# A change to a kernel

A Trainium2 kernel in raw Bass. Each change is traced through the code before it is run; then its result is given, and at the end why.

## The inputs

From the reference program:

~~~python
D_MODEL = 1024
BATCH = 1
SEQ = 2048
DEPTH = 2
CTX_LEN = 256
GRID_W = 64
N_MIXERS = 2
HGRN_HEADS = 8
HGRN_HEAD_DIM = D_MODEL // HGRN_HEADS
HGRN_WIDTH = HGRN_HEADS * HGRN_HEAD_DIM
CHUNK = 64
POOL_WINDOWS = (2, 4, 8, 16)
POOL_WIDTH = D_MODEL
POOL_GROUPS = len(POOL_WINDOWS)
POOL_GROUP_DIM = POOL_WIDTH // POOL_GROUPS
N_HGRN_LAYERS = (DEPTH + 1) // 2
N_POOL_LAYERS = DEPTH // 2
EPS = 1e-6
kernel_name = 'hybrid_hgrn2_pool_prefix_dit'
_drawn_inputs = setup_inputs
def setup_inputs(seed: int = 0) -> dict:
    key = jax.random.key(seed)
    ks = jax.random.split(key, 18)
    d, e, g = D_MODEL, HGRN_WIDTH, POOL_GROUP_DIM
    n = jax.random.normal
    return {
        'x': n(ks[0], (BATCH, SEQ, d), jnp.float32),
        'c': n(ks[1], (BATCH, d), jnp.float32),
        'ctx': n(ks[2], (BATCH, CTX_LEN, d), jnp.float32),
        'c_ctx': n(ks[3], (d,), jnp.float32),
        'ada_w': n(ks[4], (DEPTH, d, 3 * d), jnp.float32) * (0.5 * d ** -0.5),
        'ada_b': n(ks[5], (DEPTH, 3 * d), jnp.float32) * 0.02,
        'norm_w': 1.0 + 0.05 * n(ks[6], (DEPTH, d), jnp.float32),
        'hgrn_w_in': n(ks[7], (N_HGRN_LAYERS, d, 5 * e), jnp.float32) * d ** -0.5,
        'hgrn_lb_logits': 0.1 * n(ks[8], (N_HGRN_LAYERS, 2, e), jnp.float32),
        'hgrn_gnorm_w': 1.0 + 0.05 * n(ks[9], (N_HGRN_LAYERS, e), jnp.float32),
        'hgrn_w_out': n(ks[10], (N_HGRN_LAYERS, e, d), jnp.float32) * e ** -0.5,
        'pool_w_in': n(ks[11], (N_POOL_LAYERS, d, 2 * POOL_WIDTH), jnp.float32) * d ** -0.5,
        'pool_w_grp': n(ks[12], (N_POOL_LAYERS, POOL_GROUPS, g, g), jnp.float32) * g ** -0.5,
        'pool_scale': 1.0 + 0.05 * n(ks[13], (N_POOL_LAYERS, POOL_WIDTH), jnp.float32),
        'pool_w_out': n(ks[14], (N_POOL_LAYERS, POOL_WIDTH, d), jnp.float32) * POOL_WIDTH ** -0.5,
        'final_norm_w': 1.0 + 0.05 * n(ks[15], (d,), jnp.float32),
    }
def setup_inputs(seed=0):
    import zlib
    import numpy as np
    out = dict(_drawn_inputs(seed))
    spreads = {}
    factors = {'ctx': 8.0,
     'c_ctx': 8.0,
     'norm_w': 3.191,
     'hgrn_lb_logits': 8.0,
     'hgrn_gnorm_w': 5.732,
     'pool_scale': 6.186}
    for name, (base, spread) in spreads.items():
        noise = np.random.default_rng([zlib.crc32(name.encode()), seed]).standard_normal(out[name].shape)
        drawn = base * np.exp(spread * noise) if base else spread * noise
        out[name] = __import__('jax').numpy.asarray(drawn.astype(out[name].dtype))
    for name, factor in factors.items():
        out[name] = (out[name] * factor).astype(out[name].dtype)
    return out
~~~

## The kernel

This version passes the check below. Parts that the changes do not touch are left out, as marked.

~~~python
import concourse.bass as bass
from concourse import mybir
from contextlib import ExitStack
FP32 = mybir.dt.float32
FP32R = mybir.dt.float32r
BF16 = mybir.dt.bfloat16
U8 = mybir.dt.uint8
ALU = mybir.AluOpType
ACT = mybir.ActivationFunctionType
P = 128
D = 1024
KT = D // P
SEQ = 2048
CTX = 256
NCOL = CTX + SEQ
BLK = 512
NBLK = SEQ // BLK
HEADS = 8
CHUNK = 64
GRID_W = 64
WINDOWS = (2, 4, 8, 16)
EPS = 1e-6
CLAMP = 2.0 ** 60
R_ADAB, R_NORM, R_GN, R_LB, R_PS, R_C, R_CC, R_ALL = 0, 48, 64, 72, 88, 96, 104, 112
GROUPS = ([("v", "c")] + [("v", b) for b in range(NBLK)] + [("q", b) for b in range(NBLK)]
# ... lines 26 to 28 left out
NG = len(GROUPS)
SLICES = ["v", "q", "f", "b", "z"]
W_COL = {"f": 0, "b": 1, "v": 2, "q": 3, "z": 4}
NS = len(SLICES)
NHALF = 2 * NS
F0 = 9
X0 = 5
NV = 5
NX = NG - X0
NF = 10
NA = 8
LAST_OF = {k: max(i for i, g in enumerate(GROUPS) if g[0] == k) for k in SLICES}
assert NG == 23 and NX == 18
NLATE = 16
LCOL = 4 * D // NLATE
L0 = 2
def width(blk):
    return CTX if blk == "c" else BLK
def first_col(blk):
    return 0 if blk == "c" else CTX + blk * BLK
def chain_steps(fi):
    return sum(4 if i in (0, 5) else 8 for i in range(fi + 1))
NCHAIN = chain_steps(NF - 1)
def lat(fi):
    return None if fi in (0, 5) else (fi - 1 if fi < 5 else fi - 2)
CUTS = {0: [(0, 3), (0, 4)], 5: [(0, 5), (0, 6)], 9: [(0, 7), (0, 8)],
        14: [(0, 9), (1, 0)], 19: [(1, 1), (1, 2)]}
RING = 5
def hybrid_kernel(nc, x, ctx, ada_w, ada_late, vecs, w_in, w_out, pool_w_in, pool_w_grp, pool_w_out,
                  final_w, ident_in, mask_in, inv_in, out):
    x1_d = nc.dram_tensor("x1_scratch", (SEQ, D), FP32, kind="Internal").ap()
    gt_d = nc.dram_tensor("gated_scratch", (D, SEQ), FP32, kind="Internal").ap()
    gy_d = nc.dram_tensor("pooled_scratch", (D, SEQ), FP32, kind="Internal").ap()
    gate_d = nc.dram_tensor("gate_scratch", (32, P), FP32, kind="Internal").ap()
    es = ExitStack()
    with es:
        base0 = (nc.sbuf_base + 31) // 32 * 32
        top = nc.sbuf_usable_end
        cursor = [base0]
        def place(name, shape, dt):
            size = 4
            if dt == BF16:
                size = 2
            if dt == U8:
                size = 1
            n = size
            for s in shape[1:]:
                n *= s
            t = nc.alloc_sbuf_tensor_at(name, shape, dt, offset=cursor[0])
            cursor[0] += (n + 31) // 32 * 32
            assert cursor[0] <= top, (name, cursor[0], top)
            return t
        def sem(name):
            return es.enter_context(nc.semaphore(name))
        bank = [es.enter_context(nc.psum_tensor(f"bank{i}", [P, BLK], FP32)) for i in range(8)]
        PJ0, PJ1, TB, AB, U0, U1, OB, MB = range(8)
        MROW = (U0, OB, MB, PJ1)
        ident = place("ident", [P, P], FP32)
        mask = place("mask", [P, 2, P], U8)
        vcol = place("vcol", [P, R_ALL], FP32)
        eps = place("eps", [P, 1], FP32)
        zero_col = place("zero_col", [P, 1], FP32)
        gmul = place("gmul", [P, 3, KT], FP32)
        gadd = place("gadd", [P, 3, KT], FP32)
        head_tab = place("head_tab", [P, HEADS, 6], FP32)
        hv = place("hv", [P, 5], FP32)
        hg = place("hg", [P, 1], FP32)
        ssq = place("ssq", [P, 3, 18], FP32)
        rstd = place("rstd", [P, 3, 18], FP32)
        late = place("late", [P, 4 * KT], FP32)
        reset = place("reset", [P, BLK], BF16)
        held = cursor[0]
        h_hi = place("h_hi", [P, KT, NCOL], FP32R)
        h_lo = place("h_lo", [P, KT, NCOL], BF16)
        after_h = cursor[0]
        w_hi = place("w_hi", [P, RING, 4, P], FP32R)
        w_lo = place("w_lo", [P, RING, 4, P], FP32R)
        w_bf = place("w_bf", [P, RING, 4, P], BF16)
        w_raw = place("w_raw", [P, 2, 4, P], FP32)
        v_tok = place("v_tok", [P, 18, P], FP32)
        kp_at = cursor[0]
        kp = place("kp", [P, 2, BLK], FP32)
        start_at = cursor[0]
        q_t = place("q_t", [P, NBLK, BLK], FP32)
        o_t = place("o_t", [P, NBLK, BLK], FP32)
        xa = place("xa", [P, 2, BLK], FP32)
        xb = place("xb", [P, 2, BLK], FP32)
        qp = place("qp", [P, 2, BLK], FP32)
# ... lines 117 to 129 left out
        cursor[0] = late_at
        grow = place("grow", [4 * KT, P], FP32)
        cursor[0] = kp_at
        v_t = place("v_t", [P, BLK], FP32)
        cursor[0] = start_at
# ... lines 135 to 142 left out
        lbt = place("lbt", [P, 5, 16], FP32)
        assert cursor[0] <= start_end
        cursor[0] = hf0_at
        maskf = place("maskf", [P, 2, P], FP32)
        cursor[0] = held
# ... lines 148 to 152 left out
        cursor[0] = held
# ... lines 154 to 168 left out
        cursor[0] = held
        wo_raw0 = place("wo_raw0", [P, KT, NCOL], FP32)[:, :, CTX + 2 * BLK:CTX + 4 * BLK]
        cursor[0] = hf1_at
        fwb = place("fwb", [P, D], FP32)
        cursor[0] = held
# ... lines 174 to 177 left out
        cursor[0] = w_at
        wo_raw1a = place("wo_raw1a", [P, 4, D], FP32)
        wo_hi, wo_lo = (wo_hi0, wo_hi1), (wo_lo0, wo_lo1)
        def wo_raw(layer, k):
            if layer == 0:
                return wo_raw0[:, k, :]
            return wo_raw1a[:, k, :] if k < 4 else wo_raw1b[:, k - 4, :]
        def slot0(n):
            return hf1_at + (n + 1) * 2 * D * 4
        cursor[0] = w_at
        py = place("py", [P, 2, 2, NBLK, BLK], FP32)
# ... lines 189 to 191 left out
        cursor[0] = w_at + 13 * D * 4
# ... lines 193 to 196 left out
        cursor[0] = slot0(0)
# ... lines 198 to 205 left out
        dd = place("dd", [P, 2, 8, 80], FP32)
        def pw(which, m):
            a, b = {"hi": (pw_hi_a, pw_hi_b), "lo": (pw_lo_a, pw_lo_b), "bf": (pw_bf_a, pw_bf_b)}[which]
            return a[:, m, :, :] if m < 2 else b[:, m - 2, :, :]
        s = {}
        for n in """const_in vec_in set_pe set_act set_dve mod_done ahi_ready alo_ready mrow_act mrow_dve tr_done
                    hf_ready h_ready w_cut w_part proj_done proj_read v_tr v_ready clamped ln1p sg_ready f_ready
                    k_ready lf_ready scanned centred e1_ready e_ready gates_x small x_done kt_tr kt_ready a_done
                    a_masked u_done w_step q2_ready o_done o_read sq_ready o_tr rs_ln rs_ready og_mul og_ready
                    late_mm late_sum late_tr late_row gate_out gate_in late_in ohi_ready olo_ready obf_ready
                    obf0_ready yg_ready wo_cut wo_ready y_done x1_ready nrm_act xn_ready tr1_done hf1_ready
                    h1_ready pw_cut pw_part pl_chain p_ready y_mm y_read pclamped pln1p psg_ready gy_ready inv_in
                    fw_in zero_done fin_act head_vec c1_chain xn0 gy_mul0 h1_hi_ready cv_ready qp_ready h_mod""".split():
# ... lines 219 to 223 left out
        block = es.enter_context(nc.Block())
        def need(e, name, per, h, c):
            v = h * per + c
            if not isinstance(v, int) or v > 0:
                e.wait_ge(s[name], v)
        def heads(e, body):
            body(0, True, False)
            with e.Fori(1, HEADS - 1) as h:
                body(h, False, False)
            body(HEADS - 1, False, True)
        NT0 = NCOL // P
        NTL = SEQ // P
        GT0 = [(0, 2)] + [(2 + 4 * b, 4) for b in range(NBLK)]
        def load_x0(sp, t):
            if t >= 8:
                g = next(i for i, (a, n) in enumerate(GT0) if a <= t - 8 < a + n)
                sp.wait_ge(s["tr_done"], KT * (g + 1))
            src = ctx[t * P:(t + 1) * P, :] if t < 2 else x[(t - 2) * P:(t - 1) * P, :]
            sp.dma_start(xt0[:, t % 8, :], src).then_inc(s[f"x_in{t % 8}"], 16)
        def tile_of(i):
            return 4 * (NBLK - 1 - i // 4) + i % 4
        def bf_ready(e, layer, i):
            if i == 0:
                e.wait_ge(s["obf0_ready"], layer + 1)
            else:
                e.wait_ge(s["obf_ready"], (NTL - 1) * layer + i)
        def load_gated(sp, layer, i):
# ... lines 251 to 254 left out
            if i % 4 == 0:
                b = t // 4
                if layer == 0:
                    sp.wait_ge(s[f"og_out{b}"], 16 * HEADS)
                else:
                    for par in range(2):
# ... lines 261 to 277 left out
        def store_out(sp, i):
            sp.wait_ge(s["fin_act"], i + 1)
            t = tile_of(i)
            sp.dma_start(out[t * P:(t + 1) * P, :], xr[:, i % 3, :]).then_inc(s[f"out_done{i % 3}"], 16)
        def ppool_free(act, g, n):
            act.wait_ge(s["p_ready"], 1 + g * 8 + max(n - 1, 0))
        def gy_free(act, g, n):
            if n >= 2:
                act.wait_ge(s["gy_ready"], g * 8 + n - 1)
        rms_n = [0]
        def rms(act, src, junk, row, t):
            act.activation(junk, src, ACT.Square, accum_out=ssq[:, row, t:t + 1]).then_inc(s["nrm_act"], 1)
            rms_n[0] += 1
            act.wait_ge(s["nrm_act"], rms_n[0])
            act.activation(rstd[:, row, t:t + 1], ssq[:, row, t:t + 1], ACT.Ln, scale=1.0 / D,
                           bias=eps[:, 0:1]).then_inc(s["nrm_act"], 1)
            rms_n[0] += 1
            act.wait_ge(s["nrm_act"], rms_n[0])
            act.activation(rstd[:, row, t:t + 1], rstd[:, row, t:t + 1], ACT.Exp, scale=-0.5
                           ).then_inc(s["nrm_act"], 1)
            rms_n[0] += 1
        def token_stats(act, t):
            act.wait_ge(s[f"x_in{t % 8}"], 16 * (t // 8 + 1))
            rms(act, xt0[:, t % 8, :], junk0[:, :], 0, t)
        def modulate_first(act, g):
            w = GT0[g][1] * P
            for k in range(KT):
                n = KT * g + k
                act.wait_ge(s["tr_done"], n + 1)
                if n >= 2:
                    act.wait_ge(s["hf_ready"], n - 1)
                row = 1 if g == 0 else 0
                act.activation(hf0[:, n % 2, 0:w], bank[(AB, U1)[n % 2]][:, 0:w], ACT.Identity,
                               scale=gmul[:, row, k:k + 1], bias=gadd[:, row, k:k + 1]).then_inc(s["h_mod"], 1)
                if k % 2 and g + 1 < len(GT0):
                    token_stats(act, GT0[g + 1][0] + k // 2)
        @block.sync
        def _(sp):
            sp.dma_start(vrow[:, :], vecs).then_inc(s["vec_in"], 16)
            sp.dma_start(ident[:, :], ident_in).then_inc(s["const_in"], 16)
            sp.dma_start(maskf[:, :, :], mask_in).then_inc(s["const_in"], 16)
            def load_half(h, m):
                need(sp, "w_cut", NHALF, h, m - 1)
                sp.dma_start(w_raw[:, m % 2, :, :].rearrange("p k n -> p (k n)"),
                             w_in[bass.ds(h, 1), m, :, :].rearrange("a p n -> (a p) n")).then_inc(s[f"raw_in{m % 2}"], 16)
            for k in range(KT):
                sp.dma_start(ada_sb[:, k, :, :], ada_w[0, k * P:(k + 1) * P, 0:2 * D].rearrange("p (a n) -> p a n", a=2)
                             ).then_inc(s[f"ada_in{k}"], 16)
            for t in range(2):
                load_x0(sp, t)
            load_half(0, 0)
            load_half(0, 1)
            for t in range(2, 8):
                load_x0(sp, t)
            load_half(0, 2)
            def load_late(h, i):
                need(sp, "late_mm", NLATE, h, i)
                sp.dma_start(ada1[:, :], ada_late[bass.ds(h, 1), i, :, :].rearrange("a p n -> (a p) n")
                             ).then_inc(s["late_in"], 16)
            def head(h, first, last):
                for st in range(NG):
                    for dh, m in CUTS.get(st, []):
                        if not (dh and last):
                            load_half(h + dh, m)
                    if first and st == 0:
                        for t in range(8, NT0):
                            load_x0(sp, t)
                    if L0 <= st + 1 < L0 + NLATE:
                        load_late(h, st + 1 - L0)
            heads(sp, head)
            sp.wait_ge(s["proj_done"], (HEADS - 1) * NG + 21)
            for j in range(4):
                sp.dma_start(wo_raw0[:, 2 * j:2 * j + 2, :],
                             w_out[2 * j * P:2 * (j + 1) * P, :].rearrange("(k p) n -> p k n", p=P)
                             ).then_inc(s[f"wo_in{j}"], 16)
            sp.wait_ge(s["x_done"], NX * HEADS)
            load_gated(sp, 0, 0)
            sp.wait_ge(s["o_done"], NA * HEADS)
            sp.wait_ge(s["og_mul"], NBLK * HEADS)
            sp.wait_ge(s["gate_out"], 16)
            sp.dma_start(gateb[:, :], gate_d[0:KT, :].rearrange("(a k) n -> a (k n)", a=1).to_broadcast([P, D])
# ... lines 359 to 368 left out
            def load_slices(g, ms):
                for m in ms:
                    n = 8 * g + m
                    if n >= 2:
                        sp.wait_ge(s["pw_cut"], n - 1)
                    sl, half = m // 2, m % 2
                    col = (0 if sl < 2 else D) + g * 2 * P + (sl % 2) * P
                    sp.dma_start(pw_raw[:, n % 2, :, :],
                                 pw_v[:, 4 * half:4 * half + 4, col:col + P]).then_inc(s[f"praw_in{n % 2}"], 16)
# ... lines 378 to 397 left out
            store_gy(sp, 3)
            sp.wait_ge(s["proj_done"], HEADS * NG + 64)
            for j in range(2, 4):
                sp.dma_start(wo_raw1b[:, 2 * j - 4:2 * j - 2, :], w_out_v[:, 2 * j:2 * j + 2, :]
# ... lines 402 to 417 left out
                sp.wait_ge(s[f"out_done{i}"], 16 * len(range(i, NTL, 3)))
        @block.gpsimd
        def _(pool):
            pool.wait_ge(s["c1_chain"], 2)
            def cut_half(h, m):
                need(pool, f"raw_in{m % 2}", 8 * NHALF, h, 16 * (m // 2 + 1))
                b = m % RING
                prev = m - RING
                if prev >= 0:
                    need(pool, "proj_done", NG, h, LAST_OF[SLICES[prev // 2]] + 1)
                else:
                    need(pool, "proj_done", NG, h, LAST_OF[SLICES[(prev + NHALF) // 2]] + 1 - NG)
                raw = w_raw[:, m % 2, :, :]
                pool.tensor_tensor(w_hi[:, b, :, :], raw, zero_col[:, 0:1].unsqueeze(2).to_broadcast([P, 4, P]),
                                   ALU.add).then_inc(s["w_part"], 1)
                pool.tensor_copy(w_bf[:, b, :, :], raw).then_inc(s["w_part"], 1)
                need(pool, "w_part", 2 * NHALF, h, 2 * m + 1)
                pool.tensor_tensor(w_lo[:, b, :, :], raw, w_hi[:, b, :, :].bitcast(FP32),
                                   ALU.subtract).then_inc(s["w_cut"], 1)
            for m in range(3):
                cut_half(0, m)
            def head(h, first, last):
                for st in range(NG):
                    if first and st == NV:
                        pool.wait_ge(s["hf_ready"], KT * len(GT0))
                        for i in range(4):
                            pool.memset(am[:, i, :, :], 0.0).then_inc(s["zero_done"], 1)
                    fi = st - (F0 + 2)
                    if 0 <= fi < NF and lat(fi) is not None:
                        ai = lat(fi)
                        p = ai % 2
                        need(pool, "cv_ready", NF, h, fi + 1)
                        need(pool, "qp_ready", NA, h, ai + 1)
                        need(pool, "o_done", NA, h, ai - 1)
                        c = cv[:, fi, :] if fi < 5 else cv[:, fi, ::-1]
                        pool.tensor_tensor(q2[:, p, :].rearrange("p (c t) -> p c t", t=CHUNK),
                                           qp[:, p, :].rearrange("p (c t) -> p c t", t=CHUNK),
                                           c.unsqueeze(2).to_broadcast([P, 8, CHUNK]), ALU.mult
                                           ).then_inc(s["q2_ready"], 1)
                    for dh, m in CUTS.get(st, []):
                        if not (dh and last):
                            cut_half(h + dh, m)
            heads(pool, head)
            def round_gated(layer):
                for i in range(1, NTL):
                    n = NTL * layer + i
                    pool.wait_ge(s[f"ot_in{i % 2}"], 16 * (n // 2 + 1))
                    if i >= 2:
                        pool.wait_ge(s["y_done"], n - 1)
                    if n == 1:
                        pool.wait_ge(s["og_ready"], NBLK * HEADS)
                    pool.tensor_copy(og_bf[:, i % 2, :, :], og[:, i % 2, :, :]).then_inc(s["obf_ready"], 1)
# ... lines 470 to 490 left out
        def _(act):
            act.preload_act_table_set("natural_log_exp_and_others")
            sa = [0]
            def step(ins):
                sa[0] += 1
                ins.then_inc(s["set_act"], 1)
                act.wait_ge(s["set_act"], sa[0])
# ... lines 498 to 515 left out
            def head(h, first, last):
                for st in range(NG):
# ... lines 518 to 526 left out
                    else:
# ... lines 528 to 531 left out
                        if kind in "qz":
                            act.activation(xb[:, p, 0:w], pj[:, 0:w], ACT.Copy).then_inc(s["proj_read"], 1)
                        else:
                            ex.then_inc(s["proj_read"], 1)
                    fi = st - 1 - F0
                    if 0 <= fi < NF:
# ... lines 538 to 545 left out
                        need(act, "small", NF, h, fi + 1)
                        act.activation(xa[:, p, 0:n * CHUNK], xb[:, p, 0:n * CHUNK], ACT.Exp).then_inc(s["e1_ready"], 1)
                        act.activation(kexp(p, n), xb[:, p, 0:n * CHUNK], ACT.Exp, scale=-1.0).then_inc(s["e_ready"], 1)
                    if X0 <= st < NG:
                        xi = st - X0
# ... lines 551 to 553 left out
                        need(act, "clamped", NX, h, xi + 1)
                        act.activation(xa[:, p, 0:w], xa[:, p, 0:w], ACT.Ln, bias=1.0).then_inc(s["ln1p"], 1)
                        need(act, "ln1p", NX, h, xi + 1)
                        act.activation(xa[:, p, 0:w], xa[:, p, 0:w], ACT.Exp, scale=-1.0).then_inc(s["sg_ready"], 1)
                        if kind in "fb":
                            fi = st - F0
                            need(act, "f_ready", NF, h, fi + 1)
                            act.activation(xb[:, p, 0:w], xa[:, p, 0:w], ACT.Ln).then_inc(s["lf_ready"], 1)
                    fi = st - (F0 + 2)
                    if 0 <= fi < NF:
                        n = 2 if fi in (0, 5) else 4
                        need(act, "kt_tr", NF, h, fi + 1)
                        need(act, "u_done", NF, h, fi - 1)
                        act.activation(k_tok[:, fi % 2, 0:n, :],
# ... lines 568 to 597 left out
            def store_gated(act, h, bi):
                b = (NBLK - 1 - bi) % NBLK
                need(act, "og_ready", NBLK, h, bi + 1)
                row = h * P - P if bi < 0 else h * P
                act.dma_start(gt_d[bass.ds(row, P), b * BLK:(b + 1) * BLK], o_t[:, b, :]
                              ).then_inc(s[f"og_out{b}"], 16)
            def kexp(p, n):
                return xb[:, p, 0:n * CHUNK]
            heads(act, head)
            store_gated(act, HEADS, -2)
            def round_tile(layer, i):
                n = NTL * layer + i
                act.wait_ge(s[f"ot_in{i % 2}"], 16 * (n // 2 + 1))
                if i >= 2:
                    act.wait_ge(s["y_done"], n - 1)
                act.activation(og_hi[:, i % 2, :, :], og[:, i % 2, :, :], ACT.Copy).then_inc(s["ohi_ready"], 1)
                if i == 0:
                    act.activation(og_bf[:, 0, :, :], og[:, 0, :, :], ACT.Copy).then_inc(s["obf0_ready"], 1)
            def round_weights(layer, ks):
                for k in ks:
                    act.wait_ge(s[f"wo_in{k // 2}"], 16 * (layer + 1))
                    act.activation(wo_hi[layer][:, k, :], wo_raw(layer, k), ACT.Copy).then_inc(s["wo_cut"], 1)
# ... lines 620 to 679 left out
        def _(dve):
            seq = [0]
            def step(ins):
                seq[0] += 1
                ins.then_inc(s["c1_chain"], 1)
                dve.wait_ge(s["c1_chain"], seq[0])
# ... lines 686 to 691 left out
            dve.wait_ge(s["set_pe"], 1)
            dve.tensor_copy(vcol[:, :], bank[TB][:, 0:R_ALL]).then_inc(s["set_dve"], 1)
            dve.wait_ge(s["set_dve"], 1)
            step(dve.tensor_scalar(lbt[:, 0, :], vcol[:, R_LB:R_LB + 16], 0.0, None, ALU.max))
# ... lines 696 to 707 left out
            for n in range(2 * KT):
                dve.wait_ge(s["ahi_ready"], n + 1)
                dve.tensor_tensor(ada_lo[:, n % 4, :], ada_sb[:, n // 2, n % 2, :],
                                  ada_hi[:, n % 4, :].bitcast(FP32), ALU.subtract).then_inc(s["alo_ready"], 1)
            dve.wait_ge(s["set_act"], 3)
            step(dve.tensor_tensor(lbt[:, 4, :], lbt[:, 2, :], lbt[:, 3, :], ALU.add))
            step(dve.reciprocal(lbt[:, 4, :], lbt[:, 4, :]))
            step(dve.tensor_tensor(lbt[:, 0, :], lbt[:, 2, :], lbt[:, 4, :], ALU.mult))
            for d in range(2):
                step(dve.tensor_copy(head_tab[:, :, 2 * d], lbt[:, 0, 8 * d:8 * d + 8]))
                step(dve.tensor_scalar(head_tab[:, :, 2 * d + 1], lbt[:, 0, 8 * d:8 * d + 8], -1.0, 1.0,
                                       ALU.mult, ALU.add))
            step(dve.tensor_copy(head_tab[:, :, 5], vcol[:, R_GN:R_GN + 8]))
            dve.tensor_copy(late[:, :], vcol[:, R_ADAB + 2 * KT:R_ADAB + 6 * KT]).then_inc(s["late_sum"], 1)
            dve.wait_ge(s["mod_done"], 2 * KT)
            for i in range(2):
                dve.tensor_copy(mrow[:, 1, i * BLK:(i + 1) * BLK], bank[MROW[2 + i]][0:4, :]).then_inc(s["mrow_dve"], 1)
            dve.wait_ge(s["set_pe"], 2)
            m = bank[TB][:, 0:32].rearrange("p (j a) -> p j a", a=2)
            for row in range(2):
# ... lines 728 to 730 left out
                dve.scalar_tensor_tensor(gmul[:, row, :], gmul[:, row, :], 1.0, vcol[:, R_NORM:R_NORM + KT],
                                         ALU.add, ALU.mult).then_inc(s["set_dve"], 1)
            def normalise(t):
                dve.wait_ge(s["nrm_act"], 3 * (t + 1))
                dve.tensor_scalar(xt0[:, t % 8, :], xt0[:, t % 8, :], rstd[:, 0, t:t + 1], None,
                                  ALU.mult).then_inc(s["xn0"], 1)
            def split_first(g):
                t0, nt = GT0[g]
                w, col = nt * P, t0 * P
                for k in range(KT):
                    n = KT * g + k
                    dve.wait_ge(s["h_mod"], n + 1)
                    dve.tensor_copy(h_hi[:, k, col:col + w], hf0[:, n % 2, 0:w]).then_inc(s["h_ready"], 1)
                    dve.wait_ge(s["h_ready"], n + 1)
                    dve.tensor_tensor(h_lo[:, k, col:col + w], hf0[:, n % 2, 0:w],
                                      h_hi[:, k, col:col + w].bitcast(FP32), ALU.subtract
                                      ).then_inc(s["hf_ready"], 1)
                    if k % 2 and g + 1 < len(GT0):
                        normalise(GT0[g + 1][0] + k // 2)
            for t in range(2):
                normalise(t)
            split_first(0)
            def head(h, first, last):
                dve.tensor_copy(hv[:, :], head_tab[:, bass.ds(h, 1), 0:5].rearrange("p a b -> p (a b)")
                                ).then_inc(s["head_vec"], 1)
                need(dve, "head_vec", 2, h, 1)
                for st in range(NG):
                    if first and st < NBLK:
                        split_first(st + 1)
                    if first and st == F0:
# ... lines 761 to 773 left out
                    if st == 2:
                        need(dve, "og_ready", NBLK, h, 0)
                        dve.tensor_copy(hg[:, :], head_tab[:, bass.ds(h, 1), 5]).then_inc(s["head_vec"], 1)
                    if 1 <= st <= NV:
                        j = st - 1
# ... lines 779 to 787 left out
                    if 0 <= fb < NF:
# ... lines 789 to 795 left out
                        dve.tensor_tensor(b3, a3, a3[:, :, mid:mid + 1].to_broadcast([P, nch, CHUNK]),
                                          ALU.subtract).then_inc(s["centred"], 1)
                    if X0 <= st < NG:
                        xi = st - X0
# ... lines 800 to 803 left out
                        dve.tensor_scalar(xa[:, px, 0:w], xa[:, px, 0:w], CLAMP, None, ALU.min
                                          ).then_inc(s["clamped"], 1)
                    if 0 <= fb < NF:
                        need(dve, "e_ready", NF, h, fb + 1)
                        last_t = CHUNK - 1 if fwd else 0
                        e1l = a3[:, :, last_t] if fwd else a3[:, ::-1, last_t]
                        dve.tensor_copy(ge[:, fb, 1:1 + nch], e1l).then_inc(s["gates_x"], 1)
                        if fb not in (4, 9):
                            dve.tensor_copy(ge[:, fb + 1, 0:1], e1l[:, nch - 1:nch]).then_inc(s["gates_x"], 1)
                        cnt = sum(1 if i in (4, 9) else 2 for i in range(fb + 1))
                        need(dve, "gates_x", 18, h, cnt)
# ... lines 815 to 817 left out
                        if lat(fb) is not None:
                            ai = lat(fb)
                            b = GROUPS[st - 1][1]
                            need(dve, "q2_ready", NA, h, ai - 1)
                            dve.tensor_tensor(qp[:, ai % 2, :], q_t[:, b, :], xa[:, p, :], ALU.mult
                                              ).then_inc(s["qp_ready"], 1)
                        need(dve, "k_ready", NF, h, fb + 1)
                        dve.tensor_tensor(kp[:, fb % 2, 0:nch * CHUNK], kp[:, fb % 2, 0:nch * CHUNK],
                                          xb[:, p, 0:nch * CHUNK], ALU.mult).then_inc(s["x_done"], 1)
                    if X0 <= st < NG:
                        need(dve, "sg_ready", NX, h, xi + 1)
                        if kind == "q":
                            dve.scalar_tensor_tensor(q_t[:, blk, :], xb[:, px, :], float(P) ** -0.5,
                                                     xa[:, px, :], ALU.mult, ALU.mult).then_inc(s["x_done"], 1)
                        elif kind == "z":
                            dve.tensor_tensor(q_t[:, blk, :], xb[:, px, :], xa[:, px, :], ALU.mult
                                              ).then_inc(s["x_done"], 1)
                        else:
                            fi = st - F0
                            o = 0 if kind == "f" else 2
                            dve.tensor_scalar(xa[:, px, 0:w], xa[:, px, 0:w], hv[:, o + 1:o + 2],
                                              hv[:, o:o + 1], ALU.mult, ALU.add).then_inc(s["f_ready"], 1)
                            need(dve, "f_ready", NF, h, fi + 1)
                            need(dve, "kt_tr", NF, h, fi - 1)
                            if fi >= 3:
                                need(dve, "a_done", NA, h, sum(lat(i) is not None for i in range(fi - 1)))
                            dve.tensor_scalar(kp[:, fi % 2, 0:w], xa[:, px, 0:w], -1.0, 1.0,
                                              ALU.mult, ALU.add).then_inc(s["k_ready"], 1)
                            need(dve, "k_ready", NF, h, fi + 1)
                            need(dve, "lf_ready", NF, h, fi + 1)
                            logs, sums = xb[:, px, 0:w], xa[:, px, 0:w]
                            if kind == "b":
                                logs, sums = logs[:, ::-1], sums[:, ::-1]
                            dve.tensor_tensor_scan(sums, reset[:, 0:w], logs, 0.0, ALU.mult, ALU.add
                                                   ).then_inc(s["scanned"], 1)
                    fi = st - (F0 + 4)
# ... lines 854 to 889 left out
            def normalise_out(h, bi):
                b = (NBLK - 1 - bi) % NBLK
                need(dve, "rs_ready", NBLK, h, bi + 1)
                o = o_t[:, b, :].rearrange("p (a b) -> p a b", b=P)
                dve.tensor_tensor(o, o, hrs[:, :].unsqueeze(2).to_broadcast([P, 4, P]), ALU.mult
                                  ).then_inc(s["og_mul"], 1)
            def gate_out(h, bi):
                b = (NBLK - 1 - bi) % NBLK
                need(dve, "o_tr", NBLK, h, bi + 1)
                need(dve, "head_vec", 2, h, 0 if bi < 0 else 2)
                need(dve, "x_done", NX, h, NX - NBLK + bi + 1 if bi >= 0 else 0)
                dve.scalar_tensor_tensor(o_t[:, b, :], bank[MB][:, :], hg[:, 0:1], q_t[:, b, :],
                                         ALU.mult, ALU.mult).then_inc(s["og_ready"], 1)
# ... lines 903 to 908 left out
            def rest_weights(layer, ks):
                for k in ks:
                    dve.wait_ge(s["wo_cut"], KT * layer + k + 1)
                    dve.tensor_tensor(wo_lo[layer][:, k, :], wo_raw(layer, k),
                                      wo_hi[layer][:, k, :].bitcast(FP32), ALU.subtract).then_inc(s["wo_ready"], 1)
            def rest_tile(layer, i):
                n = NTL * layer + i
                dve.wait_ge(s["ohi_ready"], n + 1)
                dve.tensor_tensor(og_lo[:, i % 2, :, :], og[:, i % 2, :, :], og_hi[:, i % 2, :, :].bitcast(FP32),
                                  ALU.subtract).then_inc(s["olo_ready"], 1)
            def add_residual(layer, i):
                n = NTL * layer + i
                dve.wait_ge(s["y_done"], n + 1)
                for j in range(2):
                    y = bank[(PJ0 if i % 2 == 0 else OB) + j]
                    c = slice(j * BLK, (j + 1) * BLK)
                    dve.tensor_tensor(xn[:, i % 2, c], y[:, :], gateb[:, c], ALU.mult).then_inc(s["yg_ready"], 1)
                dve.wait_ge(s[f"xr_in{i % 3}"], 16 * (layer * len(range(i % 3, NTL, 3)) + i // 3 + 1))
                dve.wait_ge(s["yg_ready"], 2 * n + 2)
                dve.tensor_tensor(xr[:, i % 3, :], xr[:, i % 3, :], xn[:, i % 2, :], ALU.add).then_inc(s["x1_ready"], 1)
# ... lines 929 to 957 left out
            def link(ins):
                pc[0] += 1
                ins.then_inc(s["pl_chain"], 1)
                dve.wait_ge(s["pl_chain"], pc[0])
# ... lines 962 to 1018 left out
        def _(pe):
            def wide_parts(out_ap, hi, lo, m_hi, start):
                pe.matmul(out_ap, hi, m_hi, start=start, stop=False)
                pe.matmul(out_ap, lo, m_hi, start=False, stop=False)
            def narrow_part(out_ap, bf, m_lo, stop):
                return pe.matmul(out_ap, bf, m_lo, start=False, stop=stop)
# ... lines 1025 to 1043 left out
            def transposes(n0, ks, tiles, src, done, ready, ready_sem, hf_sem, banks):
                pe.wait_ge(ready_sem, ready)
                for k in ks:
                    n = n0 + k
                    if n >= 2:
                        pe.wait_ge(hf_sem, n - 1)
                    for i, t in enumerate(tiles):
                        last = pe.transpose(bank[banks[n % 2]][:, i * P:(i + 1) * P],
                                            src[:, t % 8, k * P:(k + 1) * P], ident[:, :])
                    last.then_inc(done, 1)
            def transpose_first(g, ks):
                t0, nt = GT0[g]
                transposes(KT * g, ks, range(t0, t0 + nt), xt0, s["tr_done"], t0 + nt, s["xn0"], s["h_mod"],
                           (AB, U1))
            transpose_first(0, range(KT))
            def project(h, st, first):
# ... lines 1060 to 1065 left out
                pj = bank[PJ0 + st % 2][:, 0:w]
                for k in range(KT):
                    if first and st < len(GT0):
                        if st + 1 < len(GT0):
                            transpose_first(st + 1, [k])
                        pe.wait_ge(s["hf_ready"], KT * st + k + 1)
                    b = (2 * sl + k // 4) % RING
                    wide_parts(pj, w_hi[:, b, k % 4, :], w_lo[:, b, k % 4, :], h_hi[:, k, col:col + w], k == 0)
                for k in range(KT):
                    b = (2 * sl + k // 4) % RING
                    last = narrow_part(pj, w_bf[:, b, k % 4, :], h_lo[:, k, col:col + w], k == KT - 1)
                last.then_inc(s["proj_done"], 1)
            def turn_out(h, bi):
                b = (NBLK - 1 - bi) % NBLK
                need(pe, "og_mul", NBLK, h, bi + 1)
                need(pe, "og_ready", NBLK, h, bi)
                for j in range(4):
                    last = pe.transpose(bank[MB][:, j * P:(j + 1) * P], o_t[:, b, j * P:(j + 1) * P], ident[:, :])
                last.then_inc(s["o_tr"], 1)
            def head(h, first, last_head):
                for st in range(NG):
                    project(h, st, first)
                    if 1 <= st <= NV:
# ... lines 1089 to 1092 left out
                        for i in range(nt):
                            last = pe.transpose(bank[TB][:, i * P:(i + 1) * P], v_t[:, i * P:(i + 1) * P],
                                                ident[:, :])
                        last.then_inc(s["v_tr"], 1)
                    if L0 <= st < L0 + NLATE:
                        i = st - L0
# ... lines 1099 to 1108 left out
                    if 0 <= fi < NF:
                        need(pe, "x_done", NX, h, fi + 5)
                        if fi == 0:
                            need(pe, "v_ready", NV, h, NV)
                        need(pe, "kt_ready", NF, h, fi)
                        for j in range(2 if lat(fi) is None else 4):
                            last = pe.transpose(bank[TB][:, j * P:(j + 1) * P], kp[:, fi % 2, j * P:(j + 1) * P],
                                                ident[:, :])
                        last.then_inc(s["kt_tr"], 1)
                    fi = st - (F0 + 4)
                    if 0 <= fi < NF and lat(fi) is not None:
                        ai = lat(fi)
                        b = GROUPS[F0 + fi][1]
# ... lines 1122 to 1152 left out
                    fi = st - (F0 + 2)
                    if 0 <= fi < NF:
                        if lat(fi) is not None:
                            ai = lat(fi)
                            need(pe, "a_masked", NA, h, ai)
                            for j in range(4):
                                last = pe.matmul(bank[AB][:, j * P:(j + 1) * P], kp[:, fi % 2, j * P:(j + 1) * P],
                                                 qp[:, ai % 2, j * P:(j + 1) * P], start=(j == 0), stop=True,
                                                 skip_group_check=True)
                            last.then_inc(s["a_done"], 1)
                    if st == 1 and not first:
                        turn_out(h, -1)
                    if last_head and st == L0 + NLATE:
                        pe.wait_ge(s["late_sum"], HEADS + 1)
                        pe.transpose(bank[MB][0:4 * KT, 0:P], late[:, :], ident[:, :]).then_inc(s["late_tr"], 1)
                    if st == F0 + 11:
# ... lines 1169 to 1246 left out
def kernel(**inputs):
# ... lines 1248 to 1279 left out
    for name, v in host:
        v = _np.ascontiguousarray(v)
        arrays[f"in_{name}"] = v
        args.append(nc.dram_tensor(f"in_{name}", v.shape, _mybir.dt.from_np(v.dtype), kind="ExternalInput").ap())
    args.append(nc.dram_tensor("out_0", (SEQ, D), FP32, kind="ExternalOutput").ap())
# ... lines 1285 to 1288 left out
~~~

## The check

Each version is built for the chip and then run in the instruction-level simulator with its race detector on. The run must end, and the outputs must be finite and agree with the reference within bounds. A version can fail by a data race, a semaphore race, a deadlock, NaN or inf, wrong values, a read of memory that it has not written, or a refusal by the build. The simulator fills memory that was never written with NaN and refuses most reads of bytes that still belong to an earlier tile.

## Change 1, to the kernel above

~~~diff
--- before.py
+++ after.py
@@ -51,9 +51,9 @@
 NCHAIN = chain_steps(NF - 1)
 def lat(fi):
     return None if fi in (0, 5) else (fi - 1 if fi < 5 else fi - 2)
-CUTS = {0: [(0, 3), (0, 4)], 5: [(0, 5), (0, 6)], 9: [(0, 7), (0, 8)],
-        14: [(0, 9), (1, 0)], 19: [(1, 1), (1, 2)]}
-RING = 5
+CUTS = {0: [(0, 2), (0, 3)], 5: [(0, 4), (0, 5)], 9: [(0, 6), (0, 7)],
+        14: [(0, 8), (0, 9)], 19: [(1, 0), (1, 1)]}
+RING = 4
 def hybrid_kernel(nc, x, ctx, ada_w, ada_late, vecs, w_in, w_out, pool_w_in, pool_w_grp, pool_w_out,
                   final_w, ident_in, mask_in, inv_in, out):
     x1_d = nc.dram_tensor("x1_scratch", (SEQ, D), FP32, kind="Internal").ap()
@@ -90,8 +90,8 @@
         zero_col = place("zero_col", [P, 1], FP32)
         gmul = place("gmul", [P, 3, KT], FP32)
         gadd = place("gadd", [P, 3, KT], FP32)
-        head_tab = place("head_tab", [P, HEADS, 6], FP32)
-        hv = place("hv", [P, 5], FP32)
+        head_tab = place("head_tab", [P, HEADS, 8], FP32)
+        hv = place("hv", [P, 8], FP32)
         hg = place("hg", [P, 1], FP32)
         ssq = place("ssq", [P, 3, 18], FP32)
         rstd = place("rstd", [P, 3, 18], FP32)
@@ -107,7 +107,7 @@
         w_raw = place("w_raw", [P, 2, 4, P], FP32)
         v_tok = place("v_tok", [P, 18, P], FP32)
         kp_at = cursor[0]
-        kp = place("kp", [P, 2, BLK], FP32)
+        kp = place("kp", [P, 3, BLK], FP32)
         start_at = cursor[0]
         q_t = place("q_t", [P, NBLK, BLK], FP32)
         o_t = place("o_t", [P, NBLK, BLK], FP32)
@@ -209,7 +209,7 @@
             return a[:, m, :, :] if m < 2 else b[:, m - 2, :, :]
         s = {}
         for n in """const_in vec_in set_pe set_act set_dve mod_done ahi_ready alo_ready mrow_act mrow_dve tr_done
-                    hf_ready h_ready w_cut w_part proj_done proj_read v_tr v_ready clamped ln1p sg_ready f_ready
+                    hf_ready h_ready w_cut w_part proj_done proj_read v_tr v_ready clamped ln1p sg_ready
                     k_ready lf_ready scanned centred e1_ready e_ready gates_x small x_done kt_tr kt_ready a_done
                     a_masked u_done w_step q2_ready o_done o_read sq_ready o_tr rs_ln rs_ready og_mul og_ready
                     late_mm late_sum late_tr late_row gate_out gate_in late_in ohi_ready olo_ready obf_ready
@@ -329,7 +329,6 @@
             load_half(0, 1)
             for t in range(2, 8):
                 load_x0(sp, t)
-            load_half(0, 2)
             def load_late(h, i):
                 need(sp, "late_mm", NLATE, h, i)
                 sp.dma_start(ada1[:, :], ada_late[bass.ds(h, 1), i, :, :].rearrange("a p n -> (a p) n")
@@ -434,7 +433,7 @@
                 need(pool, "w_part", 2 * NHALF, h, 2 * m + 1)
                 pool.tensor_tensor(w_lo[:, b, :, :], raw, w_hi[:, b, :, :].bitcast(FP32),
                                    ALU.subtract).then_inc(s["w_cut"], 1)
-            for m in range(3):
+            for m in range(2):
                 cut_half(0, m)
             def head(h, first, last):
                 for st in range(NG):
@@ -557,8 +556,19 @@
                         act.activation(xa[:, p, 0:w], xa[:, p, 0:w], ACT.Exp, scale=-1.0).then_inc(s["sg_ready"], 1)
                         if kind in "fb":
                             fi = st - F0
-                            need(act, "f_ready", NF, h, fi + 1)
-                            act.activation(xb[:, p, 0:w], xa[:, p, 0:w], ACT.Ln).then_inc(s["lf_ready"], 1)
+                            o = 0 if kind == "f" else 2
+                            if fi == 0:
+                                need(act, "head_vec", 2, h, 1)
+                                need(act, "v_tr", NV, h, NV)
+                            need(act, "sg_ready", NX, h, xi + 1)
+                            act.activation(xb[:, p, 0:w], xa[:, p, 0:w], ACT.Ln, scale=hv[:, o + 1:o + 2],
+                                           bias=hv[:, o:o + 1]).then_inc(s["lf_ready"], 1)
+                            need(act, "kt_tr", NF, h, fi - 2)
+                            if fi >= 4:
+                                need(act, "a_done", NA, h, sum(lat(i) is not None for i in range(fi - 2)))
+                            act.activation(kp[:, fi % 3, 0:w], xa[:, p, 0:w], ACT.Identity,
+                                           scale=hv[:, 6 + o // 2:7 + o // 2], bias=hv[:, o + 1:o + 2]
+                                           ).then_inc(s["k_ready"], 1)
                     fi = st - (F0 + 2)
                     if 0 <= fi < NF:
                         n = 2 if fi in (0, 5) else 4
@@ -717,6 +727,8 @@
                 step(dve.tensor_copy(head_tab[:, :, 2 * d], lbt[:, 0, 8 * d:8 * d + 8]))
                 step(dve.tensor_scalar(head_tab[:, :, 2 * d + 1], lbt[:, 0, 8 * d:8 * d + 8], -1.0, 1.0,
                                        ALU.mult, ALU.add))
+                step(dve.tensor_scalar(head_tab[:, :, 6 + d], lbt[:, 0, 8 * d:8 * d + 8], 1.0, None,
+                                       ALU.subtract))
             step(dve.tensor_copy(head_tab[:, :, 5], vcol[:, R_GN:R_GN + 8]))
             dve.tensor_copy(late[:, :], vcol[:, R_ADAB + 2 * KT:R_ADAB + 6 * KT]).then_inc(s["late_sum"], 1)
             dve.wait_ge(s["mod_done"], 2 * KT)
@@ -751,7 +763,7 @@
                 normalise(t)
             split_first(0)
             def head(h, first, last):
-                dve.tensor_copy(hv[:, :], head_tab[:, bass.ds(h, 1), 0:5].rearrange("p a b -> p (a b)")
+                dve.tensor_copy(hv[:, :], head_tab[:, bass.ds(h, 1), :].rearrange("p a b -> p (a b)")
                                 ).then_inc(s["head_vec"], 1)
                 need(dve, "head_vec", 2, h, 1)
                 for st in range(NG):
@@ -821,8 +833,7 @@
                             need(dve, "q2_ready", NA, h, ai - 1)
                             dve.tensor_tensor(qp[:, ai % 2, :], q_t[:, b, :], xa[:, p, :], ALU.mult
                                               ).then_inc(s["qp_ready"], 1)
-                        need(dve, "k_ready", NF, h, fb + 1)
-                        dve.tensor_tensor(kp[:, fb % 2, 0:nch * CHUNK], kp[:, fb % 2, 0:nch * CHUNK],
+                        dve.tensor_tensor(kp[:, fb % 3, 0:nch * CHUNK], kp[:, fb % 3, 0:nch * CHUNK],
                                           xb[:, p, 0:nch * CHUNK], ALU.mult).then_inc(s["x_done"], 1)
                     if X0 <= st < NG:
                         need(dve, "sg_ready", NX, h, xi + 1)
@@ -834,17 +845,8 @@
                                               ).then_inc(s["x_done"], 1)
                         else:
                             fi = st - F0
-                            o = 0 if kind == "f" else 2
-                            dve.tensor_scalar(xa[:, px, 0:w], xa[:, px, 0:w], hv[:, o + 1:o + 2],
-                                              hv[:, o:o + 1], ALU.mult, ALU.add).then_inc(s["f_ready"], 1)
-                            need(dve, "f_ready", NF, h, fi + 1)
-                            need(dve, "kt_tr", NF, h, fi - 1)
-                            if fi >= 3:
-                                need(dve, "a_done", NA, h, sum(lat(i) is not None for i in range(fi - 1)))
-                            dve.tensor_scalar(kp[:, fi % 2, 0:w], xa[:, px, 0:w], -1.0, 1.0,
-                                              ALU.mult, ALU.add).then_inc(s["k_ready"], 1)
+                            need(dve, "lf_ready", NF, h, fi + 1)
                             need(dve, "k_ready", NF, h, fi + 1)
-                            need(dve, "lf_ready", NF, h, fi + 1)
                             logs, sums = xb[:, px, 0:w], xa[:, px, 0:w]
                             if kind == "b":
                                 logs, sums = logs[:, ::-1], sums[:, ::-1]
@@ -1112,7 +1114,7 @@
                             need(pe, "v_ready", NV, h, NV)
                         need(pe, "kt_ready", NF, h, fi)
                         for j in range(2 if lat(fi) is None else 4):
-                            last = pe.transpose(bank[TB][:, j * P:(j + 1) * P], kp[:, fi % 2, j * P:(j + 1) * P],
+                            last = pe.transpose(bank[TB][:, j * P:(j + 1) * P], kp[:, fi % 3, j * P:(j + 1) * P],
                                                 ident[:, :])
                         last.then_inc(s["kt_tr"], 1)
                     fi = st - (F0 + 4)
@@ -1156,7 +1158,7 @@
                             ai = lat(fi)
                             need(pe, "a_masked", NA, h, ai)
                             for j in range(4):
-                                last = pe.matmul(bank[AB][:, j * P:(j + 1) * P], kp[:, fi % 2, j * P:(j + 1) * P],
+                                last = pe.matmul(bank[AB][:, j * P:(j + 1) * P], kp[:, fi % 3, j * P:(j + 1) * P],
                                                  qp[:, ai % 2, j * P:(j + 1) * P], start=(j == 0), stop=True,
                                                  skip_group_check=True)
                             last.then_inc(s["a_done"], 1)
~~~

### Trace

1. The hunks in order.
 - `CUTS` moves every half one place; `RING` goes from 5 to 4. This touches `w_hi`, `w_lo`, `w_bf` and their slot numbers.
 - `head_tab` has 8 columns and `hv` has 8.
 - `kp` has 3 slots, so later places move.
 - `f_ready` leaves the semaphore list.
 - sync loses `load_half(0, 2)`, and gpsimd pre-cuts two halves.
 - ACT computes log f straight from the sigmoid, and also writes `kp[:, fi % 3]`.
 - DVE fills `head_tab[:, :, 6 + d]` and copies all of `head_tab` into `hv`.
 - DVE drops the `k_ready` wait before the product and its own f and k instructions.
 - PE reads `kp[:, fi % 3]`.

2. Groups and halves. The group order starts v (0 to 4), q (5 to 8); `F0 = 9` with `NF = 10` gives f 9 to 13 and b 14 to 18, leaving z 19 to 22 of NG = 23. So `LAST_OF` is v 4, q 8, f 13, b 18, z 22. Halves are v 0,1; q 2,3; f 4,5; b 6,7; z 8,9. `b = m % RING` gives slots 0,1,2,3,0,1,2,3,0,1. PE reads `(2 * sl + k // 4) % RING`, so z (sl 4) reads slots 0 and 1. Writer and reader agree on the slot.

3. First head, early cuts. Halves 0 and 1 are cut before the loop. At st 0, m = 2 has `prev` = -2, index 8, slice z: the wait is 23h + 22 + 1 - 23 = 23h, which is 0 for head 0. m = 3 gives the same. For h = 1 it is 23, the whole previous head, while slot 2 was last read by m = 6 (b). That is stricter than necessary and safe. Halves 2 and 3 are needed first at station 5.

4. Middle cuts. m = 4 and 5 (slots 0,1) have `prev` 0 and 1, slice v: wait 5. m = 6 and 7 have `prev` 2 and 3: wait 9. m = 8 and 9 have `prev` 4 and 5: wait 14. Each names the real previous reader. The loads wait on `w_cut` for m - 1, and each parity receives five loads of 16 per head, 80 = 8 * NHALF. The raw counts hold.

5. Head boundary. Does `prev + NHALF` still name the half that last held the slot? For the next head's m = 0, `prev` = -4 and the index is 6, slice b. Half 6 lives in slot 6 % 4 = 2. Slot 0 was last filled by half 8, slice z. The old ring of 5 divided 10, so the wrap named the right slot; 4 does not divide 10.

6. The numbers for h = 0, st = 19. `cut_half(1, 0)` waits `need(pool, "proj_done", NG, h, LAST_OF["b"] + 1 - NG)` with h = 1: 23 + 19 - 23 = 19. `proj_done` is 19 once station 18 is complete. Pool then writes `w_hi[:, 0]` and `w_bf[:, 0]`, then `w_lo[:, 0]`. Stations 19 to 22 on PE read exactly those through `wide_parts` and `narrow_part`. m = 1 has index 7 and the same wait, and overwrites slot 1.

7. Can another wait of Pool supply the order? At st 19 Pool first does the q2 product for fi = 8, ai = 6, with `need(pool, "o_done", NA, h, ai - 1)`, a count of 5. That is ai 4, fi 6, done by PE at its station 19 by `fi = st - (F0 + 4)`. This may keep Pool behind the projection of station 19. Nothing in it reaches projections 20, 21 or 22. `cv_ready` for fi 8 and `qp_ready` for ai 6 come from group 17. The raw load waits only for `w_cut` of the previous half.

8. Does the other side order it, with PE waiting before the write? Part of `project` is left out, but a `w_cut` wait for z can only cover cuts through half 9. Pool's cut of the next head comes later, and a wait on it could not make the overwrite safe, since z would then read the next head's v weights. The reverse order needs Pool to wait for 23h + 23, and no printed line of `cut_half` does so. The Trainium skill's overview says engines run independently and synchronize only through semaphores. The pair is unordered.

9. `kp` slots. ACT waits `kt_tr` fi - 2, which covers transpose fi - 3, the former holder of slot fi % 3. For fi = 4 the `a_done` count sums lat over i = 0,1: 1, covering fi 1. For fi = 9 it sums i = 0 to 6: 5, covering fi 6. For fi = 0 it waits all `v_tr`, so `v_t`, which shares `kp_at`, has been read. This closes.

10. fi = 9 now uses slot 0, the bytes of `v_t`. The next head's `v_t` is written after its v projection. Its exact wait is left out. PE reads of `kp` for fi 9 are at station 20, ahead of the next head's projection, and the skill's TensorE page states that matmuls start and end in program order. A wait on that projection, if it is there, covers them.

11. Gate algebra: column 6 + d is lb - 1, so k = (lb - 1)s + (1 - lb) = 1 - f. `hv[:, 6 + o // 2]` picks 6 or 7, written before the copy to `hv`. ACT waits `head_vec` 2h + 1 before the first read; DVE rewrites `hv` next head after `k_ready` of fi 9. ACT waits `sg_ready` for its own Exp before Ln.

12. The scan overwrites `xa` and reads `xb`; both `lf_ready` and `k_ready` are waited just before it. The product at the following station therefore has k already landed, so the removed wait is covered. `xa`, `xb` and `hv` are SBUF fp32 operands with [P, 1] scale and bias, which ScalarE accepts.

13. Space: the ring frees 2048 + 2048 + 1024 = 5120 bytes per partition, and `kp` adds 2048, the tables 76 before padding. `wo_raw1a` at `w_at` takes 16384 bytes; the ring plus raw region is now 24576 long. Nothing points to a shortage.

14. Weighing. The wrap in step 5 is structural, on every head but the last: Pool writes slots 0 and 1 while z of the same head still needs them. Wrong gates for z would follow too, yet the unordered access is met as it happens, in head 0. No cycle of waits was found earlier. The expected failure is a data race on `w_hi`, `w_lo` or `w_bf` between Pool and PE.

Verdict before the run: it fails with a data race (chance of passing: 3 in 100).

### Result

The version failed with a data race.

~~~text
RaceCondition: Single-core race (core 0)
READ(w_hi_65) without proper synchronization with prior op WRITE(w_hi_65) which is Pool instruction #47, but this READ is only synchronized with Pool instructions through #44.
Prior Instruction I-958 :  PL TensorTensor wait:S[proj_done]>=19 out=[dt.float32r@w_hi_65_set:[[2048, 128], [1, 512]]] in=[dt.float32@w_raw_68_set:[[1024, 128], [1, 512]], dt.float32@zero_col_53_set:[[1, 128], [0, 4], [0, 128]]] op=AluOpType.add  update:S[w_part]++1
Current Instruction I-8065 :  PE Matmult wait:S[proj_read]>=19 out=[dt.float32@bank0_set:[[512, 128], [1, 512]]] in=[dt.float32r@h_hi_63_set+1280:[[18432, 128], [1, 512]], dt.float32r@w_hi_65_set:[[2048, 128], [1, 128]]] start_tensor_calc=True stop_tensor_calc=False tile_size=(128, 128) tile_position=(0, 0) 
~~~

## Trying a fix

Steps 5 and 6 found it. Pool's write I-958, waiting for `proj_done` 19, fills `w_hi` slot 0; PE's I-8065, waiting for `proj_read` 19, reads z there, synchronized with Pool only through #44. `prev + NHALF` must become the last half of slot `b`.

~~~diff
--- before.py
+++ after.py
@@ -426,5 +426,6 @@
                     need(pool, "proj_done", NG, h, LAST_OF[SLICES[prev // 2]] + 1)
                 else:
-                    need(pool, "proj_done", NG, h, LAST_OF[SLICES[(prev + NHALF) // 2]] + 1 - NG)
+                    held_by = max(j for j in range(NHALF) if j % RING == b)
+                    need(pool, "proj_done", NG, h, LAST_OF[SLICES[held_by // 2]] + 1 - NG)
                 raw = w_raw[:, m % 2, :, :]
                 pool.tensor_tensor(w_hi[:, b, :, :], raw, zero_col[:, 0:1].unsqueeze(2).to_broadcast([P, 4, P]),
~~~

For m = 0 to 3 the holders become 8, 9, 6 and 7, so the next head's first two cuts wait for 23h + 23 of the current head. Pool now stands at station 19 until projection 22, but its q2 for fi = 8 is issued first, and fi = 9 is needed only after that projection, so no cycle shows. The raw loads need only older cuts. Left-out waits and overlays moved by the smaller ring remain the main risk. Chance of passing: 82 in 100.

The patched version failed with a data race.

~~~text
RaceCondition: Single-core race (core 0)
READ(q_t_71) without proper synchronization with prior op WRITE(gateb_106) that updates gate_in to 16, but this READ only waited on gate_in >= 0. The prior op is SDMA packets on HWDGE queue of SP (qSPDynamicHW) engines 0,1,2,3,4,5,6,7,8,9,10,11,12,13,14,15 (#242 on engine 0).
Prior Instruction I-509 :  SP DMACopy wait:S[gate_out]>=16 out=[dt.float32@gateb_106_set:[[1024, 128], [1, 1024]]] in=[dt.float32@gate_scratch_set:[[0, 128], [1, 1024]]] queue=qSPDynamicHW mode=Copy oob_is_err=True cce_op=AluOpType.bypass single_packet=False ant_dge_precooked=True  update:S[gate_in]+=16
[cut]
~~~

### A second try, on top of the first

The first fault is gone; a second one, which it hid, now shows. The message is cut, so the reader of `q_t` is not named. SP's copy I-509 into `gateb` waits for `gate_out` 16, after `x_done`, `o_done` and `og_mul`. None of these covers `gate_out` on DVE, which reads `q_t` and then raises `og_ready`; it is the likely reader. The change lets `q_t` slide: the ring frees 5120 bytes, `kp` takes 2048, so `q_t` lies 3072 lower against `w_at`. Overlays placed by a fixed distance from `w_at` did not move with it; `gateb` is likely one. The repair has to supply the missing wait, `og_ready` 32, and the old distance, because the same slide exposes other overlays of `q_t`, `o_t` and what follows.

~~~diff
--- before.py
+++ after.py
@@ -109,4 +109,5 @@
         kp_at = cursor[0]
         kp = place("kp", [P, 3, BLK], FP32)
+        cursor[0] += 3072
         start_at = cursor[0]
         q_t = place("q_t", [P, NBLK, BLK], FP32)
@@ -354,4 +355,5 @@
             sp.wait_ge(s["o_done"], NA * HEADS)
             sp.wait_ge(s["og_mul"], NBLK * HEADS)
+            sp.wait_ge(s["og_ready"], NBLK * HEADS)
             sp.wait_ge(s["gate_out"], 16)
             sp.dma_start(gateb[:, :], gate_d[0:KT, :].rearrange("(a k) n -> a (k n)", a=1).to_broadcast([P, D])
~~~

The copy into `gateb` now follows all 32 `og_ready` increments, and no printed line of `gate_out` waits for that copy. The 3072 bytes put `q_t` and all places after it at their old distance from `w_at`. The total exceeds the original by only the 64 bytes of `head_tab`, which the build may refuse if nothing was spare. The wider `kp` may still meet a left-out overlay that the two-slot buffer avoided. Chance of passing: 77 in 100.

The patched version passed the check.

The run confirms that the two patches together pass; the patched version was not run on a chip. They cure both faults, but the padding or the `og_ready` wait may be superfluous, and the second try's statement that the repair has to supply both is not shown. The place of `gateb` was a guess at left-out lines, and the reader of `q_t` was a guess because the message is cut. Given up are 3072 of the bytes freed and any overlap of the next head's first two cuts with the z projections.

## Why change 1 failed

The rule is in the code: a new half may enter a ring slot only after the last PE read of the half held there. Before the change `prev + NHALF` named that half, because 5 divides NHALF = 10.

The second fault has its own rule: a write through an overlay must be ordered after the last accesses of the bytes it takes over, for instance by a wait on those accesses or on anything ordered after them, and an overlay placed by distance can meet another tensor when the places before that tensor change size. What likely protected `q_t` before was distance, since the copy into `gateb` had no wait for `og_ready`. The passing run does not separate the distance from the wait.

The Trainium skill's overview says engines synchronize only through semaphores, so a chip is exposed too; not run.

The trace in hindsight. The forecast of the first failure was right, and by the true cause. Step 5 decided it ("4 does not divide 10"), and step 6 derived the wait of 19. Step 7 kept station 19 possibly ordered by `o_done`; the message fits that, with its read likely at station 20.

The trace missed the second fault. Step 1 noted that later places move, and step 13 added up the space, but neither asked which overlays would then meet `q_t`.

One side remark in step 7 is false: "The raw load waits only for `w_cut` of the previous half". The count is NHALF * h + m - 1, so for (1, 0) it is 9, reached by half 8, not half 9.

Step 9 is too broad where it calls transpose fi - 3 "the former holder of slot fi % 3". Three does not divide NF = 10, so for fi = 0 the count 10h - 2 is reached by the previous head's fi 7 (slot 1), while slot 0 was last held by its fi 9. The conclusion still stands, because the `v_tr` wait at fi = 0 comes after those PE reads in PE's program order.

Step 8 leaned on the left-out waits of `project`; the first message settles that doubt. Step 10 rests on an unprinted `v_t` wait; the patched version's pass fits it but does not show the line.

To carry over. When a ring's size changes, recompute the slot of the previous occupant across the loop boundary: a wrap by items per iteration names the right occupant only if the ring divides that count, or if slots are numbered globally. Then recheck every overlay placed by distance, because the places after the ring move too.
